# A change to a kernel

A Trainium2 kernel in Tile. Each change is traced through the code before it is run; then its result is given, and at the end why.

## The inputs

From the reference program:

~~~python
D_MODEL = 1024
BATCH = 1
SEQ = 1024
DEPTH = 2
GRID_W = 64
CTX_LEN = 256
DEEPNORM_ALPHA = (2 * DEPTH) ** 0.25
DEEPNORM_BETA = (8 * DEPTH) ** -0.25
LN_EPS = 1e-6
N_EVEN = (DEPTH + 1) // 2
N_ODD = DEPTH // 2
GLA_HEADS = 4
GLA_DK = 64
GLA_DV = 128
GLA_QK_W = GLA_HEADS * GLA_DK
GLA_V_W = GLA_HEADS * GLA_DV
GLA_GATE_RANK = 16
GLA_TAU = 16.0
GLA_CHUNK = 64
MLA_HEADS = 8
MLA_NOPE = 64
MLA_ROPE = 32
MLA_V = 64
MLA_Q_RANK = 256
MLA_KV_RANK = 128
MLA_V_W = MLA_HEADS * MLA_V
MLA_SCALE = (MLA_NOPE + MLA_ROPE) ** -0.5
ROPE_BASE = 10000.0
Q_BLOCK = 128
FNET_GROUPS = 4
FNET_GROUP_CH = 128
FNET_W = FNET_GROUPS * FNET_GROUP_CH
SGU_GROUPS = 4
SGU_GROUP_CH = 128
SGU_W = SGU_GROUPS * SGU_GROUP_CH
SGU_CHUNK = 128
EVEN_IN_SIZES = (GLA_QK_W, GLA_QK_W, GLA_V_W, 2 * GLA_GATE_RANK, GLA_V_W,
                 MLA_Q_RANK, MLA_KV_RANK, MLA_ROPE, MLA_V_W)
ODD_IN_SIZES = (FNET_W, FNET_W, SGU_W, SGU_W, SGU_W)
EVEN_OUT_IN = GLA_V_W + MLA_V_W
def setup_inputs(seed: int = 0) -> dict:
    key = jax.random.key(seed)
    ks = iter(jax.random.split(key, 24))
    nrm = lambda shape, scale: jax.random.normal(next(ks), shape, jnp.float32) * scale
    D = D_MODEL
    return {
        "x": nrm((BATCH, SEQ, D), 1.0),
        "c": nrm((BATCH, D), 1.0),
        "ctx": nrm((BATCH, CTX_LEN, D), 1.0),
        "c_ctx": nrm((D,), 1.0),
        "ada_w": nrm((DEPTH, D, 3 * D), D ** -0.5),
        "ada_b": nrm((DEPTH, 3 * D), 0.02),
        "post_ln_g": 1.0 + nrm((DEPTH, D), 0.02),
        "post_ln_b": nrm((DEPTH, D), 0.02),
        "even_w_in": nrm((N_EVEN, D, sum(EVEN_IN_SIZES)), D ** -0.5),
        "gla_w2": nrm((N_EVEN, 2, GLA_GATE_RANK, GLA_QK_W), GLA_GATE_RANK ** -0.5),
        "gla_b": nrm((N_EVEN, 2, GLA_QK_W), 0.1),
        "gla_norm_g": 1.0 + nrm((N_EVEN, GLA_DV), 0.02),
        "mla_q_norm_g": 1.0 + nrm((N_EVEN, MLA_Q_RANK), 0.02),
        "mla_w_uq": nrm((N_EVEN, MLA_Q_RANK, MLA_HEADS * (MLA_NOPE + MLA_ROPE)), MLA_Q_RANK ** -0.5),
        "mla_kv_norm_g": 1.0 + nrm((N_EVEN, MLA_KV_RANK), 0.02),
        "mla_w_ukv": nrm((N_EVEN, MLA_KV_RANK, MLA_HEADS * (MLA_NOPE + MLA_V)), MLA_KV_RANK ** -0.5),
        "even_w_out": nrm((N_EVEN, EVEN_OUT_IN, D), EVEN_OUT_IN ** -0.5 * DEEPNORM_BETA),
        "odd_w_in": nrm((N_ODD, D, sum(ODD_IN_SIZES)), D ** -0.5),
        "sgu_w": nrm((N_ODD, SGU_GROUPS, SGU_CHUNK, SGU_CHUNK), SGU_CHUNK ** -0.5),
        "sgu_b": 1.0 + nrm((N_ODD, SGU_GROUPS, SGU_CHUNK), 0.1),
        "odd_w_out": nrm((N_ODD, ODD_OUT_IN, D), ODD_OUT_IN ** -0.5 * DEEPNORM_BETA),
    }
def setup_inputs(seed=0):
    import zlib
    import numpy as np
    out = dict(_drawn_inputs(seed))
    spreads = {}
    factors = {'ctx': 6.571,
     'c_ctx': 3.327,
     'ada_b': 4.256,
     'gla_b': 7.918,
     'gla_norm_g': 33.499,
     'mla_q_norm_g': 8.0,
     'mla_w_uq': 3.881,
     'mla_kv_norm_g': 8.0,
     'sgu_b': 5.474}
    for name, (base, spread) in spreads.items():
        noise = np.random.default_rng([zlib.crc32(name.encode()), seed]).standard_normal(out[name].shape)
        drawn = base * np.exp(spread * noise) if base else spread * noise
        out[name] = __import__('jax').numpy.asarray(drawn.astype(out[name].dtype))
    for name, factor in factors.items():
        out[name] = (out[name] * factor).astype(out[name].dtype)
    return out
~~~

## The kernel

This version passes the check below. Parts that the changes do not touch are left out, as marked.

~~~python
from contextlib import ExitStack
import itertools
import math
import numpy as np
import concourse.bass as bass
import concourse.tile as tile
from concourse import mybir
from concourse.masks import make_identity
from concourse._compat import with_exitstack
F32 = mybir.dt.float32
F32R = mybir.dt.float32r
I32 = mybir.dt.int32
AF = mybir.ActivationFunctionType
ALU = mybir.AluOpType
AX = mybir.AxisListType
PSUM = bass.MemoryType.PSUM
P = 128
D = 1024
N = 1024
L = 256
KD = D // P
NT = N // P
ALPHA = 4.0 ** 0.25
EPS = 1e-6
MLA_SCALE = 96.0 ** -0.5
def f32(ap):
    return ap.bitcast(F32)
class Weights:
    def __init__(self, k, items, ahead=1):
        self.k, self.items, self.ahead, self.q = k, list(items), ahead, []
    def fill(self, n):
        while self.items and len(self.q) < n:
            self.q.append(self.k.weight(*self.items.pop(0)))
    def next(self):
        self.fill(1 + self.ahead)
        return self.q.pop(0)
def weave(*streams):
    live = [[g, t, 0.0] for g, t in streams]
    while live:
        s = min(live, key=lambda z: z[2] / z[1])
        try:
            d = next(s[0])
            s[2] += d
            yield d
        except StopIteration:
            live.remove(s)
def chain(*gens):
    for g in gens:
        yield from g
def lull(t):
    yield t
def scaled(gen, f):
    for d in gen:
        yield d * f
def run(g):
    for _ in g:
        pass
class K:
    def __init__(self, ctx, tc, A, out, dbg):
        self.ctx, self.tc, self.nc, self.A, self.out, self.dbg = ctx, tc, tc.nc, A, out, dbg or {}
    def D(self, name, ap):
        if name in self.dbg:
            self.nc.sync.dma_start(self.dbg[name], ap)
    def b4(self, dt=F32, shape=(P, 1024), name="b4"):
        return self.big.tile(list(shape), dt, tag="b4", name=name)
    def w2(self, shape=(P, 512), dt=F32, name="w"):
        return self.wk.tile(list(shape), dt, tag="w", name=name)
    def bank(self, name="ps"):
        return self.ps.tile([P, 512], F32, tag="bank", name=name)
    SETS = {AF.Exp: "natural_log_exp_and_others", AF.Ln: "natural_log_exp_and_others",
# ... lines 71 to 84 left out
    act_set, act_run, act_load = None, (), None
    gla_done = cq_done = mg_done = False
    def order(self, a, b):
        self.tc.add_manual_dep(a.ins, b.ins.name, mybir.DependencyInfo(mybir.DependencyClass.NoSync, mybir.DependencyReason.DATA), reason="act tables")
    def split(self, src, shape, hi=None, lo=None, alloc=None, hi_eng="act", lo_eng=None):
        alloc = alloc or self.b4
        hi = alloc(F32R, shape, name="hi") if hi is None else hi
        lo = alloc(F32R, shape, name="lo") if lo is None else lo
        if hi_eng == "act":
            self.nc.scalar.copy(out=hi, in_=src)
        elif hi_eng == "pool":
            self.nc.gpsimd.tensor_scalar(out=hi, in0=src, scalar1=1.0, scalar2=1.0, op0=ALU.mult, op1=ALU.mult)
        else:
            self.nc.vector.tensor_copy(out=hi, in_=src)
        (lo_eng or self.nc.vector).tensor_tensor(out=lo, in0=src, in1=f32(hi), op=ALU.subtract)
        return hi, lo
    def mm3(self, out, lhs, rhs, start, stop):
        t = self.nc.tensor
        t.matmul(out, lhs[0], rhs[0], start=start, stop=False)
        t.matmul(out, lhs[0], rhs[1], start=False, stop=False)
        t.matmul(out, lhs[1], rhs[0], start=False, stop=stop)
    def weight(self, src, shape, hi_eng="act", lo_eng=None):
        raw = self.b4(F32, shape, name="wraw")
        self.nc.sync.dma_start(raw, src)
        return self.split(raw, shape, hi_eng=hi_eng, lo_eng=lo_eng)
    def proj_steps(self, w, h, evac, width=512, n=N, first=0):
        for s in range(first, n, width):
            ps = self.bank()
            for k in range(KD):
                lhs = (w[0][:, k, :], w[1][:, k, :])
                rhs = (h[0][k][:, s:s + width], h[1][k][:, s:s + width])
                self.mm3(ps[:, :width], lhs, rhs, k == 0, k == KD - 1)
                if k % 2 and k < KD - 1:
                    yield 1.3 * width / 512
            evac(ps, s)
            yield 1.3 * width / 512
    def proj(self, *a, **kw):
        for _ in self.proj_steps(*a, **kw):
            pass
    def lr_stack(self, ps, st, n):
        self.nc.scalar.copy(out=st[0:32], in_=ps[64:96, :n])
        self.nc.scalar.copy(out=st[64:96], in_=ps[64:96, :n])
        self.nc.vector.tensor_tensor(out=st[32:64], in0=ps[64:96, :n], in1=f32(st[0:32]), op=ALU.subtract)
    def move(self, out, in_):
        self.nc.sync.dma_start(f32(out), f32(in_))
    def spill(self, name, rows=P, cols=N):
        return self.dr.tile([rows, cols], F32, name=name)
    def to_dram(self, dst, func=None, scale=1.0):
        def ev(ps, s, n=512):
            t = self.w2((P, n), name="ev")
            self.nc.scalar.copy(out=t, in_=ps[:, :n])
            self.nc.scalar.dma_start(dst[:, s:s + n], t)
        return ev
    def rstd_small(self, var, nm):
        nc = self.nc
        r = self.sm.tile([P, nm], F32, tag="rstd", name="rstd")
        nc.gpsimd.tensor_scalar(out=r, in0=var, scalar1=EPS, scalar2=0.0, op0=ALU.add, op1=ALU.add)
        nc.gpsimd.tensor_tensor(out=r, in0=r, in1=self.mhalf[:, 0:nm], op=ALU.pow)
        return r
    def ln_stats(self, x, neg=True):
        nc = self.nc
        st = self.sm.tile([P, 2, 6], F32, tag="bnst", name="bnst")
        for i in range(2):
            nc.vector.bn_stats(out=st[:, i, :], in_=x[:, i * 512:(i + 1) * 512])
        mv = self.sm.tile([P, 2], F32, tag="bnmv", name="bnmv")
# ... lines 150 to 153 left out
        nm = self.sm.tile([P, 1], F32, tag="nm", name="nm")
        nc.gpsimd.tensor_scalar(out=nm, in0=mv[:, 0:1], scalar1=r, scalar2=-1.0, op0=ALU.mult, op1=ALU.mult)
        return r, nm
def consts(k):
    nc, A = k.nc, k.A
    c = k.cpool
    k.ident = c.tile([P, P], F32, name="ident")
    make_identity(nc, k.ident)
    k.eps_c = c.tile([P, 1], F32, name="eps_c")
    nc.vector.memset(k.eps_c, EPS)
    k.one_c = c.tile([P, 2], F32, name="one_c")
    nc.vector.memset(k.one_c, 1.0)
    k.mhalf = c.tile([P, 32], F32, name="mhalf")
    nc.vector.memset(k.mhalf, -0.5)
    k.ones = c.tile([P, P], F32, name="ones")
    nc.vector.memset(k.ones, 1.0)
def load_norm(k, src):
    nc = k.nc
    xt = k.b4(name="xt")
    nc.sync.dma_start(xt, src)
    r, nm = k.ln_stats(xt)
    nc.scalar.activation(out=xt, in_=xt, func=AF.Identity, scale=r, bias=nm)
    return xt
def modulation(k, j, which, cB, name, queue, bufs=None):
    aw = k.b4(name="aw")
    queue.dma_start(aw, k.A["ada0"][which, j])
    o = k.sm.tile([P, 1], F32, tag=f"{name}{which}", name=name, bufs=bufs)
    k.nc.vector.tensor_tensor_reduce(out=aw, in0=aw, in1=cB, scale=1.0, scalar=k.ab[:, j, which:which + 1],
                                     op0=ALU.mult, op1=ALU.add, accum_out=o)
    return o
def silu_rows(k, c):
    nc = k.nc
    row, o = k.b4(F32, (1, D), name="crow"), k.b4(name="cB")
    nc.sync.dma_start(row, c)
    k.act(row, row, AF.Silu)
    for s in range(0, D, 512):
        ps = k.bank()
        nc.tensor.matmul(ps, k.ones[0:1, :], row[:, s:s + 512], start=True, stop=True)
        nc.scalar.copy(out=o[:, s:s + 512], in_=ps)
    return o
T_CKV, T_KR, T_GK, T_GQ, T_CQ, T_GG, T_MG = 0, 1, 2, 4, 6, 8, 12
FIRST = (T_GQ, T_GQ + 1, T_GK, T_GK + 1, T_KR, T_CKV)
ORDER = "m w w r m w w r m w r m m x r x x x r m C s r s m s s r s s s s"
PLO, DVEV, REST_CONSTS = (2, 4), (2, 4), T_KR
def startup(k, context):
    nc, A = k.nc, k.A
    cB = silu_rows(k, A["c"])
    small = k.cpool.tile([P, 156], F32, name="small")
# ... lines 202 to 207 left out
    tiles, ws, mods = FIRST, [], []
    h = ([], [])
    later = []
    def catch_up():
        while later:
            later.pop(0)()
    def weight():
        n = len(ws)
        raw, hi, lo = k.b4(F32, (P, KD, P), name="wraw"), k.b4(F32R, (P, KD, P), name="hi"), k.b4(F32R, (P, KD, P), name="lo")
        nc.sync.dma_start(raw, A["we"][tiles[n]])
        nc.scalar.copy(out=hi, in_=raw)
        ws.append((hi, lo))
        eng = nc.gpsimd if n in PLO else nc.vector
        eng.tensor_tensor(out=lo, in0=raw, in1=f32(hi), op=ALU.subtract)
        catch_up()
        for j in range(len(h[0])):
            products(n, j)
    def mod():
        j = len(mods)
        mods.append([])
        for w in range(2):
            mods[j].append(modulation(k, j, w, cB, f"mod{j}", nc.sync, 1))
            catch_up()
    def affine(out, in_, j):
        sh, sc = mods[j]
        if out is not in_:
            nc.scalar.activation(out=out, in_=in_, func=AF.Identity, scale=sc, bias=sh)
        else:
            nc.gpsimd.tensor_scalar(out=out, in0=in_, scalar1=sc, scalar2=sh, op0=ALU.mult, op1=ALU.add)
    def part(j, x, o):
        hi, lo = h[0][j][:, o:o + 512], h[1][j][:, o:o + 512]
        nc.scalar.copy(out=hi, in_=x)
        sub = lambda: nc.vector.tensor_tensor(out=lo, in0=x, in1=f32(hi), op=ALU.subtract)
        if o:
            later.append(sub)
            return
        sub()
        for t in range(len(ws) if acc else 0):
            products(t, j)
    def ready(j, x):
        for z in h:
            z.append(k.b4(F32R, name="h"))
        part(j, x, 0)
    def products(t, j):
        cnt[t] += 1
        k.mm3(acc[t], (ws[t][0][:, j, :], ws[t][1][:, j, :]), (h[0][j][:, :512], h[1][j][:, :512]), cnt[t] == 1, cnt[t] == KD)
    def second(j):
        ps = k.bank()
        for i in range(4):
            nc.tensor.transpose(ps[:, i * P:(i + 1) * P], xs[i][:, j * P:(j + 1) * P], k.ident)
        t = k.w2(name="x2")
        affine(t, ps, j)
        part(j, t, 512)
# ... lines 261 to 279 left out
    for e in ORDER.split():
# ... lines 281 to 295 left out
        else:
            evac = even_state(k)
            next(context)
    catch_up()
    for n, t in enumerate(tiles):
        evac[t](acc[n], 0)
    k.keep = dict(zip(tiles, ws))
    def rest():
        for t in tiles:
            if t == REST_CONSTS:
                gla_consts(k)
            yield from k.proj_steps(k.keep[t], h, evac[t], first=512)
            if t in (T_GQ, T_GQ + 1):
                del k.keep[t]
    return h, rest()
def startup_ctx(k, res):
    nc, A = k.nc, k.A
    ccB = k.b4(name="ccB")
    nc.sync.dma_start(ccB, A["c_ctx"].broadcast_to([P, D]))
    k.act(ccB, ccB, AF.Silu)
    cs = [load_norm(k, A["ctx"][i * P:(i + 1) * P, :]) for i in range(2)]
    yield 3.0
    for j in range(KD):
        sh, sc = (modulation(k, j, w, ccB, "modc", nc.sync) for w in range(2))
        if j % 4 == 0:
            hi, lo = k.b4(F32R, (P, 4, L), name="chi"), k.b4(F32R, (P, 4, L), name="clo")
        ps = k.bank()
        for i in range(2):
            nc.tensor.transpose(ps[:, i * P:(i + 1) * P], cs[i][:, j * P:(j + 1) * P], k.ident)
        t = k.w2((P, L), name="ct")
        nc.scalar.activation(out=t, in_=ps[:, :L], func=AF.Identity, scale=sc, bias=sh)
        res.append(k.split(t, None, hi=hi[:, j % 4, :], lo=lo[:, j % 4, :]))
        yield 3.0
def even_state(k):
    nc, A = k.nc, k.A
    k.ckvd = k.spill("ckvd", P, N + L)
    k.krd = k.spill("krd", 32, N + L)
    k.st = k.b4(F32R, name="lrst")
    nc.gpsimd.memset(f32(k.st[96:98, :]), 1.0)
    k.dup = {}
    cs = k.b4(F32, (64, N), name="cs")
    nc.sync.dma_start(cs[0:32, :], A["cos"][0:32, :])
    nc.sync.dma_start(cs[32:64, :], A["sin"][0:32, :])
    def ev(ps, s):
        o = slice(s, s + 512)
        k.lr_stack(ps, k.st[:, o], 512)
        t, r = k.w2((32, 512), name="krt"), k.w2((32, 512), name="krr")
        nc.vector.tensor_tensor(out=r, in0=ps[0:32, :], in1=cs[0:32, o], op=ALU.mult)
        nc.vector.tensor_tensor(out=t, in0=ps[32:64, :], in1=cs[32:64, o], op=ALU.mult)
        nc.vector.tensor_tensor(out=r, in0=r, in1=t, op=ALU.add)
        nc.gpsimd.dma_start(k.krd[:, o], r)
    return {T_KR: ev, T_GQ: dup_ev(k, "q", 0, 64 ** -0.5), T_GQ + 1: dup_ev(k, "q", 1, 64 ** -0.5),
            T_GK + 1: dup_ev(k, "k", 1, 1.0), T_GK: dup_ev(k, "k", 0, 1.0), T_CKV: k.to_dram(k.ckvd)}
CTX_T, FIRST_T, FILL, CTX_TILES = 19.0, 31.0, 2, (T_KR, T_GK, T_CKV, T_GK + 1)
def in_proj_a(k, h, hc, first, context, W):
    nc = k.nc
    run(weave((first, FIRST_T), (context, CTX_T)))
    hc = ([c[0] for c in hc], [c[1] for c in hc])
    def evc(ps, s):
        k.lr_stack(ps, k.stc, L)
        r = k.w2((32, L), name="krr")
        nc.scalar.copy(out=r, in_=ps[0:32, :L])
        nc.scalar.dma_start(k.krd[:, N:], r)
    def evk(p):
        def ev(ps, s):
            for hh in range(2):
                for d in range(2):
                    cp = nc.scalar.copy if d == hh else nc.vector.tensor_copy
                    cp(out=k.cx[64 * d:64 * d + 64, 2 * p + hh, :], in_=ps[64 * hh:64 * hh + 64, :L])
        return ev
    W.fill(FILL)
    evs = {T_GK + 1: evk(1), T_GK: evk(0), T_KR: evc, T_CKV: lambda ps, s: k.to_dram(k.ckvd)(ps, N, L)}
    for t in CTX_TILES:
        k.proj(k.keep.pop(t), hc, evs[t], width=L, n=L)
    k.gv = [None] * (NT // 2 + 1)
    def values():
        wv = [W.next() for _ in range(KD // 2)]
        for i in (NT, NT + 1, *range(NT)):
            src = h if i < NT else hc
            if i % 2 == 0:
                k.gv[i // 2] = k.b4(F32, (P, 2, 512), name="gv")
            ps = k.bank()
            o = slice((i % NT) * P, (i % NT) * P + P)
            for kk in range(KD):
                k.mm3(ps, (src[0][kk][:, o], src[1][kk][:, o]),
                      (wv[kk // 2][0][:, kk % 2, :], wv[kk // 2][1][:, kk % 2, :]), kk == 0, kk == KD - 1)
                if kk == 3:
                    yield 2.6
            nc.scalar.copy(out=k.gv[i // 2][:, i % 2, :], in_=ps)
            yield 2.6
    k.S = [dict() for _ in range(4)]
    run(weave((values(), 52.0), (chain(gla_a(k, 0, k.S[0]), rms_ckv(k), gla_a(k, 1, k.S[1])), 52.0)))
def dup_ev(k, nm, p, sc):
    def ev(ps, s):
        if s == 0:
            for hh in range(2):
                k.dup[nm, 2 * p + hh] = k.b4(name="dup")
        for hh in range(2):
            for d in range(2):
                o, x = k.dup[nm, 2 * p + hh][64 * d:64 * d + 64, s:s + 512], ps[64 * hh:64 * hh + 64, :]
                if d == hh or s:
                    k.nc.scalar.activation(out=o, in_=x, func=AF.Copy, scale=sc)
                else:
                    k.nc.vector.tensor_scalar(out=o, in0=x, scalar1=sc, scalar2=None, op0=ALU.mult)
    return ev
def even_weights(k):
    A = k.A
    T = lambda t: (A["we"][t], (P, KD, P))
    V = lambda i: (A["wgv"][i], (P, 2, 512))
    return ([V(i) for i in range(4)]
            + [T(T_CQ + t) for t in range(2)] + [T(T_MG + t) for t in range(4)] + [T(T_GG + t) for t in range(4)])
def in_proj_b(k, h, W):
    nc = k.nc
    k.cqd = [k.spill(f"cqd{t}") for t in range(2)]
    k.mgd = [k.spill(f"mgd{t}") for t in range(4)]
    k.ygd = [k.spill(f"ygd{t}") for t in range(4)]
    for d in k.cqd:
        yield from k.proj_steps(W.next(), h, k.to_dram(d))
    k.cq_done = True
    for d in k.mgd:
        yield from k.proj_steps(W.next(), h, k.to_dram(d))
    k.mg_done = True
    def gated(t):
        def ev(ps, s):
            assert k.gla_done
            g, o = k.w2(name="gg"), k.w2(name="ogr")
            nc.sync.dma_start(o, k.ogd[t][:, s:s + 512])
            k.act(g, ps, AF.Silu)
            nc.vector.tensor_tensor(out=g, in0=g, in1=o, op=ALU.mult)
            nc.gpsimd.dma_start(k.ygd[t][:, s:s + 512], g)
        return ev
    for t in range(4):
        yield from k.proj_steps(W.next(), h, gated(t))
# ... lines 429 to 444 left out
def gla_a(k, hd, S):
    nc = k.nc
    T = nc.tensor
    gl = [k.b4(F32R, (P, 8, P), name="ghl") for _ in range(2)]
    gc = k.w2((P, 2, 2, P), F32R, name="gc")
    for b, tiles in enumerate(((8, 9), (0, 1, 2, 3), (4, 5, 6, 7))):
# ... lines 451 to 465 left out
    for t in range(2):
        o = ps[:, t * 256:(t + 1) * 256]
        first = True
        for g in range(2):
            T.matmul(o, gc[:, g, t, :], k.cum[:, 256:512], start=first, stop=False)
            first = False
        oo = ps[:, t * 256 + t * P:t * 256 + t * P + P]
        T.matmul(oo, gc[:, 0, 1 - t, :], k.cum[:, 512:640], start=False, stop=False)
        T.matmul(oo, gc[:, 1, 1 - t, :], k.cum[:, 512:640], start=False, stop=True)
    ec = k.w2((P, L), name="ec")
    pv = ps.rearrange("p (t d c) -> p t d c", t=2, d=2)
# ... lines 477 to 488 left out
    s0 = k.sm.tile([P, P], F32, tag="sctx", name="sctx", bufs=2)
# ... lines 490 to 495 left out
    w = k.sm.tile([P, 17], F32, tag="gw", name="gw")
    hs = k.sm.tile([P, 2, 16], F32, tag="ghs", name="ghs")
    for b in range(4):
        ps = k.bank("pscum")
        for t in range(2):
            o = ps[:, t * 256:(t + 1) * 256]
            T.matmul(o, gl[0][:, 2 * b + t, :], k.cum[:, 0:256], start=True, stop=False)
            T.matmul(o, gl[1][:, 2 * b + t, :], k.cum[:, 0:256], start=False, stop=True)
        pv = ps.rearrange("p (t d c) -> p t d c", t=2, d=2)
        for e, sc in ((eP, 1.0), (eN, -1.0)):
# ... lines 506 to 517 left out
    rq = k.sm.tile([P, 16], F32, tag="grq", name="grq")
# ... lines 519 to 526 left out
    S.update(qd=qd, kd=kd, qh=qh, eN=eN, s0=s0, w=w)
    yield 4.0
def gla_b(k, hd, S):
    nc = k.nc
    T = nc.tensor
# ... lines 532 to 560 left out
            yield 1.5
    for b in range(2):
        pa = [k.bank("psatt") for _ in range(2)]
        for t in range(4):
            o = slice((4 * b + t) * P, (4 * b + t + 1) * P)
            for d in range(2):
                T.matmul(pa[d][:, t * P:(t + 1) * P], kd[64 * d:64 * d + 64, o], qd[64 * d:64 * d + 64, o], start=True, stop=True)
        att = k.att[:, b]
        for c in range(2):
            r = slice(64 * c, 64 * c + 64)
            v = [x[r].rearrange("p (t x) -> p t x", x=P)[:, :, r] for x in pa]
            m = lambda z: z[r].rearrange("p (o x) -> p o x", o=1).broadcast_to([64, 4, 64])
            nc.vector.tensor_tensor(out=att[r, :, r], in0=v[0], in1=m(k.m12), op=ALU.mult)
            nc.vector.copy_predicated(out=att[r, :, r], mask=m(k.mlow), data=v[1])
        yield 2.0
    yield 3.0
    for b in range(2):
        att = k.att[:, b]
        po = k.bank("pso")
        for t in range(4):
            i = 4 * b + t
            T.matmul(po[:, t * P:(t + 1) * P], k.gv[i // 2][:, i % 2, vs], att[:, t, :], start=True, stop=False)
            for c in range(2):
                ch = 2 * i + c
                T.matmul(po[:, t * P + 64 * c:t * P + 64 * c + 64], Tst[ch // 8][:, ch % 8, :], qh[:, ch * 64:ch * 64 + 64], start=False, stop=c == 1)
            if t == 1:
                yield 1.3
        sq = k.w2(name="sq")
        nc.scalar.activation(out=sq, in_=po, func=AF.Square)
        yield 2.0
        pv = k.bank("psvar")
        T.matmul(pv, k.ones, sq, start=True, stop=True)
        rs = sq
        k.act(rs, pv, AF.Ln, scale=1.0 / P, bias=k.eps_c)
        k.act(rs, rs, AF.Exp, scale=-0.5)
        og = k.w2(name="og")
        nc.vector.scalar_tensor_tensor(out=og, in0=po, scalar=k.gng, in1=rs, op0=ALU.mult, op1=ALU.mult)
        nc.gpsimd.dma_start(k.ogd[hd][:, b * 512:(b + 1) * 512], og)
        yield 2.0
GLA_T, RAMP, ADA_T = 150.0, 5.0, 45.0
def gla(k):
    k.ogd = [k.spill(f"ogd{i}") for i in range(4)]
    k.att = k.b4(F32, (P, 2, 4, P), name="att")
    k.nc.gpsimd.memset(k.att, 0.0)
    for hd in range(4):
        st = [(gla_b(k, hd, k.S[hd]), 24.0)]
        if hd < 2:
            st.append((gla_a(k, hd + 2, k.S[hd + 2]), 20.0))
        elif hd == 2:
            st.append((rms_cq(k), 12.0))
        yield from weave(*st)
    k.gla_done = True
def ada_rest(k):
    nc, A = k.nc, k.A
    k.gate, cols = [], []
    def finish(m, a):
        ps = k.bank()
        if m in (1, 2):
            for j in range(KD):
                nc.tensor.matmul(ps[:, 2 * j:2 * j + 2], a[:, j * P:(j + 1) * P], k.one_c, start=True, stop=True)
            o = k.cpool.tile([P, KD], F32, name=f"mod1_{m}")
            nc.vector.tensor_scalar(out=o, in0=ps[:, 0:2 * KD].rearrange("p (a b) -> p a b", b=2)[:, :, 0],
                                    scalar1=float(m == 2), scalar2=None, op0=ALU.add)
            cols.append(o)
        else:
            g = k.dr.tile([1, D], F32, name=f"gate{m}")
            for s in range(2):
                ps = k.bank() if s else ps
                nc.tensor.matmul(ps, k.ones, a[:, s * 512:(s + 1) * 512], start=True, stop=True)
                row = k.w2((1, 512), name="grow")
                nc.scalar.copy(out=row, in_=ps[0:1, :])
                nc.scalar.dma_start(g[:, s * 512:(s + 1) * 512], row)
            k.gate.append(g)
    before = None
    for m in range(4):
        a = k.b4(name="acc")
        nc.gpsimd.memset(a, 0.0)
        nc.sync.dma_start(a[0:1, :], A["ada_b1"][m:m + 1, :])
        for kt in range(KD):
            raw = k.b4(name="araw")
            nc.sync.dma_start(raw, A["ada1"][m, kt * P:(kt + 1) * P, :])
            nc.vector.scalar_tensor_tensor(out=a, in0=raw, scalar=k.sc[:, kt:kt + 1], in1=a, op0=ALU.mult, op1=ALU.add)
            yield 1.0
            if kt == 1 and before:
                finish(*before)
        before = m, a
    k.sh1, k.s1 = cols
    k.last_gate = lambda: finish(*before)
def rms_T(k, dr, o, rank):
# ... lines 650 to 672 left out
    for i, d in enumerate(dr):
# ... lines 674 to 676 left out
        nc.gpsimd.dma_start(d[:, o], xi)
def rms_ckv(k):
    for s, n in KBLK:
        yield from rms_T(k, [k.ckvd], slice(s, s + n), 128)
def rms_cq(k):
    assert k.cq_done
    for s in range(0, N, 512):
        yield from rms_T(k, k.cqd, slice(s, s + 512), 256)
        yield 3.0
NK = (N + L) // P
KBLK = ((0, 512), (512, 512), (1024, 256))
def cols(x, s, n):
    return x[0][:, s:s + n] if s < N else x[1][:, s - N:s - N + n]
def mla_ramp(k):
    nc, A = k.nc, k.A
    k.wq = []
    for i in range(2):
        k.wq.append(k.weight(A["wuq"][i], (P, 2, 512)))
        yield 0.5
    k.cqn = []
    for t in range(2):
        x = k.b4(name="cq")
        nc.sync.dma_start(x, k.cqd[t])
        k.cqn.append(k.split(x, (P, N)))
        yield 0.5
    x, xc = k.b4(name="ckvr"), k.w2((P, L), name="ckvx")
    nc.sync.dma_start(x, k.ckvd[:, 0:N])
    nc.sync.dma_start(xc, k.ckvd[:, N:])
    cx = k.b4(F32R, (P, 2, L), name="ckx")
    k.ckn = [(a, cx[:, i, :]) for i, a in enumerate(k.split(x, (P, N)))]
    k.split(xc, None, hi=cx[:, 0, :], lo=cx[:, 1, :])
    yield 1.0
    k.wkv = k.weight(A["wukv"], (P, 1024))
    yield 1.0
    k.ktx = k.b4(F32R, (P, 4, L), name="ktx")
    k.kt = [None, None]
    k.Q, k.R = [None] * 8, {}
    yield from mla_qr(k, 0)
    mla_keys(k, 0)
    yield 1.0
    yield from mla_qk(k, 0)
    yield from mla_prep(k, 0)
    assert k.mg_done
    for t in range(4):
        x = k.b4(name="mg")
        nc.sync.dma_start(x, k.mgd[t])
        k.act(x, x, AF.Silu)
        nc.scalar.dma_start(k.mgd[t], x)
        yield 0.5
# ... lines 726 to 763 left out
def mla_qk(k, hd):
    R = k.R
# ... lines 766 to 781 left out
def mla_prep(k, hd):
    nc = k.nc
    T = nc.tensor
    R = k.R
# ... lines 786 to 796 left out
    mx = k.sm.tile([P, 8, 3], F32, tag="mx", name="mx")
# ... lines 798 to 803 left out
    m8 = k.sm.tile([P, 8], F32, tag="m8", name="m8")
# ... lines 805 to 808 left out
    mr = k.sm.tile([8, P], F32R, tag="mr", name="mr", bufs=2)
# ... lines 810 to 812 left out
def mla(k):
    nc, A = k.nc, k.A
    T = nc.tensor
    V, Vl = [], []
    for j in range(NK):
        V.append(k.b4(F32R, name="V"))
# ... lines 819 to 829 left out
    def vhi(j, hd):
        return V[j][:, 96 * hd:96 * hd + 96]
    def vlo(j, hd):
        c = 64 * (hd % 4)
        return V[j][:, 768 + c:832 + c] if hd < 4 else Vl[j // 4][:, j % 4, c:c + 64]
    k.last_gate()
    k.mg, k.pq = [None] * 4, []
    def attend(hd):
# ... lines 838 to 845 left out
        def second(s, j):
# ... lines 847 to 849 left out
            hi, lo = pp.pop((s, j))
            T.matmul(a[0:96, :], vhi(j, hd), hi, start=j == 0, stop=False)
            T.matmul(a[0:64, :], vlo(j, hd), hi, start=False, stop=False)
            T.matmul(a[0:96, :], vhi(j, hd), lo, start=False, stop=j == NK - 1)
            if j == NK - 1:
                o = slice(s, s + 512)
# ... lines 856 to 861 left out
        for n, (s, j) in enumerate(steps):
            o = slice(s, s + 512)
            ps = k.bank("pss")
            kc = [cols(c, j * P, P) for c in kt]
            T.matmul(ps, kc[0], q[0][:, o], start=True, stop=False)
            T.matmul(ps, kc[0][0:96], q[1][0:96, o], start=False, stop=False)
            T.matmul(ps, kc[1][0:96], q[0][0:96, o], start=False, stop=True)
            p = k.w2(name="pexp")
            k.act(p, ps, AF.Exp, scale=MLA_SCALE)
# ... lines 871 to 883 left out
    for hd in range(8):
        st = [(attend(hd), 26.0)]
        if hd < 7:
# ... lines 887 to 890 left out
            if hd == 3:
                pre.insert(0, scaled(mla_qr(k, 4), 0.8))
                t += 4.2
            st.append((chain(*pre), PREP * t))
        if hd == 6:
            st.append((itertools.islice(ahead, EARLY), 2.5 * EARLY))
        if hd == 7:
            st.append((ahead, 2.5 * (8 - EARLY)))
        run(weave(*st))
PREP, LAG, MAXT, EARLY = 1.4, 5, 1.1, 2
LO_ENG = (0, 1)
# ... lines 902 to 918 left out
def out_weight(k, wsrc, j):
    raw = k.b4(name="owr")
    k.nc.sync.dma_start(raw, wsrc[j * P:(j + 1) * P, :])
    k.nc.gpsimd.tensor_tensor(out=raw, in0=raw, in1=k.ogate, op=ALU.mult)
    k.ow[j] = k.split(raw, (P, 1024))
def split_y(k, yt, j):
    for hf in range(2):
        hi, lo = k.b4(F32R, (P, 2, 512), name="yh"), k.b4(F32R, (P, 2, 512), name="yl")
        for e in range(2):
            k.oy[hf][j + e] = k.split(yt[e][:, hf * 512:hf * 512 + 512], None, hi=hi[:, e, :], lo=lo[:, e, :])
def out_proj(k, order, rest, layer, resid, done):
    nc, A = k.nc, k.A
    ps = {}
    def mm(i, js, first, last):
        o = slice((i % 4) * P, (i % 4) * P + P)
        for s in range(2):
            if first:
                ps[i, s] = k.bank("pso")
            for n, j in enumerate(js):
                yy, w = k.oy[i // 4][j], k.ow[j]
                c = slice(s * 512, (s + 1) * 512)
                k.mm3(ps[i, s], (yy[0][:, o], yy[1][:, o]), (w[0][:, c], w[1][:, c]), first and n == 0, last and n == len(js) - 1)
    def finish(i):
        x = resid(i)
        st = k.sm.tile([P, 2, 6], F32, tag="bnst", name="bnst")
# ... lines 944 to 947 left out
        mv = k.sm.tile([P, 2], F32, tag="bnmv", name="bnmv")
# ... lines 949 to 955 left out
    for i in range(3):
        mm(i, order[:4], True, False)
        yield
    rest()
    g, b = (load_rows(k, r) for r in (A["plg"][layer:layer + 1, :], A["plb"][layer:layer + 1, :]))
    for i in range(3):
        mm(i, order[4:], False, True)
        finish(i)
        yield
# ... lines 965 to 968 left out
def load_rows(k, src):
    t = k.b4(name="rowB")
    k.nc.sync.dma_start(t, src.broadcast_to([P, D]))
    return t
def even_tail(k, W):
    nc, A = k.nc, k.A
    k.x1 = [k.dr.tile([P, D], F32, name=f"x1_{i}") for i in range(NT)]
    def rest():
        for t in range(4, KD):
            out_weight(k, A["wo0"], t)
        for t in range(0, 4, 2):
            k.D("ym%d" % t, k.mg[t])
            k.D("ym%d" % (t + 1), k.mg[t + 1])
            split_y(k, k.mg[t:t + 2], 4 + t)
    def resid(i):
        x = k.b4(name="xr")
        nc.sync.dma_start(x, A["x"][i * P:(i + 1) * P, :])
        return x
    pend = {}
    def done(i, x, c):
        nc.gpsimd.dma_start(k.x1[i], x)
        k.D("x1_%d" % i, x)
        r, nm = k.ln_stats(x)
        pend[i] = k.b4(name="xn1")
        nc.scalar.activation(out=pend[i], in_=x, func=AF.Identity, scale=r, bias=nm)
    k.h1 = [[], []]
    def transposed(hf):
        for j in range(KD):
            if j % 2 == 0:
                hi, lo = k.b4(F32R, (P, 2, 512), name="h1h"), k.b4(F32R, (P, 2, 512), name="h1l")
            ps = k.bank()
            for t in range(4):
                nc.tensor.transpose(ps[:, t * P:(t + 1) * P], pend[4 * hf + t][:, j * P:(j + 1) * P], k.ident)
            hh = k.w2(name="h1")
            nc.scalar.activation(out=hh, in_=ps, func=AF.Identity, scale=k.s1[:, j:j + 1], bias=k.sh1[:, j:j + 1])
            k.h1[hf].append(k.split(hh, None, hi=hi[:, j % 2, :], lo=lo[:, j % 2, :], hi_eng="dve"))
            yield 0.65
    first = transposed(0)
    for n, _ in enumerate(out_proj(k, list(range(KD)), rest, 0, resid, done), 1):
        if n in TR0:
            run(itertools.islice(first, TR0[n]))
        if n == WN:
            W.fill(WF)
    return transposed(1)
T_U, T_SG, T_FG = 0, 4, 8
WF, WN = 2, 9
TR0, TR1 = {8: 4, 9: 4}, (12.0, 5.2)
DFT = {3: [(0, 0)], 4: [(1, 0), (0, 1)], 5: [(1, 1), (0, 2)], 6: [(1, 2), (0, 3)], 7: [(1, 3)]}
def natural_steps(k, w, half, evac):
    ps = [k.bank("psn") for _ in range(4)]
    for c in range(KD // 2):
        x = w(c)
        for t in range(4):
            o = slice(t * P, (t + 1) * P)
            for e in range(2):
                hh = k.h1[half][2 * c + e]
                k.mm3(ps[t], (hh[0][:, o], hh[1][:, o]), (x[0][:, e, :], x[1][:, e, :]), c + e == 0, 2 * c + e == KD - 1)
            if c == KD // 2 - 1:
                evac(4 * half + t, ps[t])
            yield 1.3
def proj1(k, w, evac):
    for s in range(2):
        ps = k.bank()
        for j in range(KD):
            k.mm3(ps, (w[0][:, j, :], w[1][:, j, :]), k.h1[s][j], j == 0, j == KD - 1)
        evac(ps, s * 512)
def odd_weights(k):
    A = k.A
    T = lambda t0: [(A["wd"][t], (P, KD, P)) for t in range(t0, t0 + 4)]
    N4 = lambda w: [(w[i], (P, 2, 512)) for i in range(KD // 2)]
    return N4(A["wf1"]) + N4(A["wv1"]) + T(T_U) + T(T_SG) + T(T_FG)
def odd(k, transposed, W):
    nc, A = k.nc, k.A
    T = nc.tensor
    f = [k.b4(F32, (P, 2, 512), name="f") for _ in range(NT // 2)]
    wf = []
    def wnext(c):
        if c == len(wf):
            wf.append(W.next())
        return wf[c]
    ev = lambda i, ps: nc.scalar.copy(out=f[i // 2][:, i % 2, :], in_=ps)
    run(weave((natural_steps(k, wnext, 0, ev), 20.8), (chain(lull(TR1[0]), transposed), TR1[0] + TR1[1])))
    odd_consts(k)
    run(natural_steps(k, wnext, 1, ev))
    del wf[:]
    W.fill(2)
    UR, UI = butterflies(k, f)
    del f
    X, fr = {}, []
    def dft(stage, g):
        if stage == 0:
            X[g] = dft_tokens(k, [z and z[:, g * P:(g + 1) * P] for z in UR], [z and z[:, g * P:(g + 1) * P] for z in UI])
        else:
            fr.append(dft_channels(k, X.pop(g)))
            k.D("fr%d" % g, fr[-1])
    wv = [W.next() for _ in range(KD // 2)]
    vg = [k.b4(F32, (P, 2, 512), name="vg") for _ in range(NT // 2)]
    mv = k.cpool.tile([P, NT * 4, 2], F32, name="vmv")
    for i in range(NT):
# ... lines 1068 to 1076 left out
        st = k.sm.tile([P, 4, 6], F32, tag="vst", name="vst")
# ... lines 1078 to 1080 left out
    rs = k.cpool.tile([P, NT * 4], F32, name="vrs")
# ... lines 1082 to 1098 left out
        def ev(ps, s):
            g = k.w2(name="gs")
            k.act(g, ps, AF.Silu)
            nc.vector.tensor_tensor(out=gu[t][:, s:s + 512], in0=gu[t][:, s:s + 512], in1=g, op=ALU.mult)
# ... lines 1103 to 1120 left out
        def ev(ps, s):
            g = k.w2(name="gs")
            k.act(g, ps, AF.Silu)
            nc.vector.tensor_tensor(out=fr[t][:, s:s + 512], in0=fr[t][:, s:s + 512], in1=g, op=ALU.mult)
        proj1(k, w, ev)
    return fr, gu
def odd_consts(k):
    nc, A = k.nc, k.A
    k.tw = [k.b4(name="tw") for _ in range(2)]
    for i in range(2):
        nc.sync.dma_start(k.tw[i], A["tw"][:, i])
    cs = k.b4(F32R, (P, 2, 256), name="ccss")
    k.ccss = k.split(k.tw[1][:, 768:], None, hi=cs[:, 0, :], lo=cs[:, 1, :])
    sg = k.b4(F32, (P, 8, P), name="sgu")
    k.sguw, k.sgub = sg[:, 0:4, :], sg[:, 4:8, :]
    nc.sync.dma_start(k.sguw, A["sguw"])
    nc.sync.dma_start(k.sgub.rearrange("p a b -> p (a b)"), A["sgub"].broadcast_to([P, 512]))
def butterflies(k, f):
    V = k.nc.vector
# ... lines 1140 to 1161 left out
def dft_tokens(k, R, I):
    T = k.nc.tensor
# ... lines 1164 to 1167 left out
    for r in range(1, 4):
        o = ps[r // 2][:, 256 * (r % 2):256 * (r % 2) + 256]
        T.matmul(o, R[r], w(512 * r - 256, 256), start=True, stop=False)
        T.matmul(o, I[r], w(512 * r, 256), start=False, stop=True)
    x = [k.b4(F32R, (P, 2, 512), name="fx") for _ in range(2)]
    parts = lambda z, n: z.rearrange("p (r i j) -> p r i j", i=2, j=n)
# ... lines 1174 to 1179 left out
def dft_channels(k, x):
    V = k.nc.vector
    cc, ss = ([z[:, c:c + P] for z in k.ccss] for c in (0, P))
    xs = lambda i, n: [z[:, i, 0:n] for z in x]
    a, b, e = [k.bank("psfo") for _ in range(3)]
    k.mm3(b, ss, xs(1, 512), True, True)
    k.mm3(a, cc, xs(0, 512), True, True)
    k.mm3(e[:, 0:2], cc, xs(1, 2), True, True)
    bs = k.w2(name="fs")
    k.nc.scalar.copy(out=bs, in_=b)
    o = k.b4(name="fr")
    ov = o.rearrange("p (j r) -> p r j", r=8)
    V.tensor_copy(out=ov[:, 0, 0:1], in_=a[:, 0:1])
    V.tensor_copy(out=ov[:, 0, 64:65], in_=e[:, 0:1])
    rj = lambda z: z[:, 128:512].rearrange("p (r j) -> p r j", r=3)
    for out, s, op in ((ov[:, 1:4, :], rj, ALU.subtract), (ov[:, 7:4:-1, ::-1], rj, ALU.add),
                       (ov[:, 4, 0:64], lambda z: z[:, 64:128], ALU.subtract), (ov[:, 4, :63:-1], lambda z: z[:, 64:128], ALU.add),
                       (ov[:, 0, 1:64], lambda z: z[:, 1:64], ALU.subtract), (ov[:, 0, :64:-1], lambda z: z[:, 1:64], ALU.add)):
        V.tensor_tensor(out=out, in0=s(a), in1=s(bs), op=op)
    return o
def odd_tail(k, fr):
    nc, A = k.nc, k.A
    def rest():
        for t in range(4):
            if t % 2 == 0:
                split_y(k, fr[t:t + 2], t)
            out_weight(k, A["wo1"], t)
    def resid(i):
        x = k.b4(name="xr")
        nc.sync.dma_start(x, k.x1[i])
        return x
    run(out_proj(k, [4, 5, 6, 7, 0, 1, 2, 3], rest, 1, resid, lambda i, x, c: nc.sync.dma_start(k.out[i * P:(i + 1) * P, c], x[:, c])))
@with_exitstack
def hybrid(ctx: ExitStack, tc, A, out, dbg=None):
    k = K(ctx, tc, A, out, dbg)
    pool = lambda name, bufs=1, **kw: tc.tile_pool(name=name, bufs=bufs, **kw)
    enter = ctx.enter_context
    k.cpool, k.sm = enter(pool("const")), enter(pool("small", 4))
    k.ps = enter(pool("ps", 8, space=PSUM))
    k.dr = enter(pool("dram", 1, space=bass.MemoryType.DRAM))
    k.wk, k.big = enter(pool("work", 8)), enter(pool("big", 45))
    consts(k)
    W = Weights(k, even_weights(k))
    hc = []
    context = startup_ctx(k, hc)
    h, first = startup(k, context)
    in_proj_a(k, h, hc, first, context, W)
    run(weave((in_proj_b(k, h, W), 103.0), (chain(gla(k), scaled(mla_ramp(k), RAMP)), GLA_T + RAMP * 30), (ada_rest(k), ADA_T)))
    mla(k)
    W = Weights(k, odd_weights(k))
    transposed = even_tail(k, W)
    fr, gu = odd(k, transposed, W)
    for i in range(8):
        k.D("y%d" % i, (fr + gu)[i])
    odd_tail(k, fr)
def layout(inp):
    f = lambda n: np.asarray(inp[n])
    A = {}
    A["x"] = f("x")[0]
    A["ctx"] = f("ctx")[0]
    A["c"], A["c_ctx"] = f("c").reshape(1, D), f("c_ctx").reshape(1, D)
    cc = f("c")[0].reshape(KD, P).T
    ab = f("ada_b")
    ab0 = ab[0, :2048].reshape(2, KD, P).transpose(2, 1, 0).reshape(P, 16)
    aw = f("ada_w")
    A["ada0"] = aw[0][:, :2048].reshape(D, 2, KD, P).transpose(1, 2, 3, 0)
    W = f("even_w_in")[0]
    offs = np.cumsum([256, 256, 512, 32, 512, 256, 128, 32, 512])[:-1]
    gq, gk, gv, lr, gg, cq, ckv, kr, mg = np.split(W, offs, 1)
    sw = (np.arange(32) + 16) % 32
    we = np.concatenate([ckv, kr, kr[:, sw], lr, lr, gk, gq, cq, gg, mg], 1)
    tileT = lambda w: w.reshape(KD, P, -1, P).transpose(2, 1, 0, 3)
    A["we"] = tileT(we)
    A["wgv"] = gv.reshape(KD // 2, 2, P, 512).transpose(0, 2, 1, 3)
    inv = (10000.0 ** (-np.arange(8, dtype=np.float32) / np.float32(8))).astype(np.float32)
    t = np.arange(N)
    ang = np.concatenate([(t // 64).astype(np.float32)[:, None] * inv, (t % 64).astype(np.float32)[:, None] * inv], -1)
    co, si = np.cos(ang.astype(np.float64)).T, np.sin(ang.astype(np.float64)).T
    A["cos"] = np.tile(co, (8, 1)).astype(np.float32)
    A["sin"] = np.tile(np.concatenate([-si, si]), (4, 1)).astype(np.float32)
    w2, gb = f("gla_w2")[0], f("gla_b")[0]
    wz = np.zeros((P, 4, 2, 64), np.float32)
    for rep in range(3):
        for d in range(2):
            wz[32 * rep + 16 * d:32 * rep + 16 * d + 16, :, d, :] = w2[d].reshape(16, 4, 64)
    for d in range(2):
        wz[96:98, :, d, :] = gb[d].reshape(4, 64)
# ... lines 1267 to 1269 left out
    same = (s // 64) == (t // 64)
    cm = 64 * (t // 64) + 31
    cf = np.where(same, (s <= t) * 1.0 - (s <= cm) * 1.0, 0.0)
    cb = np.where(same, (s >= t) * 1.0 - (s >= cm + 1) * 1.0, 0.0)
    A["cum"] = (np.concatenate([cf, cb, (s > t) * 1.0, (s < t) * 1.0, np.ones((P, P))], 1) / 16).astype(np.float32)
    s, t = np.arange(P)[:, None] % 64, np.arange(64)[None, :]
    m12 = ((s <= t) * 1.0 + (s == t) * 1.0).astype(np.float32)
    mlow = (s > t).astype(np.float32)
    mlag = np.concatenate([f("mla_q_norm_g")[0].reshape(2, P), f("mla_kv_norm_g")[0].reshape(1, P)]).T
    uq = f("mla_w_uq")[0].reshape(256, 8, 96)
    un, ur, us = uq[:, :, :64], uq[:, :, 64:], uq[:, :, 64:][:, :, sw]
    uq = np.stack([un.reshape(256, 512), np.concatenate([ur.reshape(256, 256), us.reshape(256, 256)], 1)])
    A["wuq"] = uq.reshape(2, 2, P, 512).transpose(0, 2, 1, 3)
    ukv = f("mla_w_ukv")[0].reshape(P, 8, 128)
    A["wukv"] = np.concatenate([ukv[:, :, :64].reshape(P, 512), ukv[:, :, 64:].reshape(P, 512)], 1)
    A["wo0"] = f("even_w_out")[0]
    A["wo1"] = f("odd_w_out")[0]
    A["plg"], A["plb"] = f("post_ln_g"), f("post_ln_b")
    A["ada1"] = np.stack([aw[0][:, 2048:], aw[1][:, :1024], aw[1][:, 1024:2048], aw[1][:, 2048:]])
    A["ada_b1"] = np.stack([ab[0][2048:], ab[1][:1024], ab[1][1024:2048], ab[1][2048:]])
    wf, wfg, wu, wv, wsg = np.split(f("odd_w_in")[0], 5, 1)
    A["wd"] = tileT(np.concatenate([wu, wsg, wfg], 1))
    A["wf1"], A["wv1"] = (w.reshape(KD // 2, 2, P, 512).transpose(0, 2, 1, 3) for w in (wf, wv))
    A["sguw"] = f("sgu_w")[0].transpose(2, 0, 1)
    A["sgub"] = f("sgu_b")[0].reshape(1, 512)
    i = np.arange(P)
    ph = 2 * np.pi * (i[:, None] * i[None, :] % P) / P
    tw = []
    for r, n in ((0, 64), (4, 64), (1, P), (2, P), (3, P)):
        th = 2 * np.pi * (i[:, None] * (8 * np.arange(n) + r)[None, :] % N) / N
        co, si = np.cos(th), np.sin(th)
        if r == 0:
            si[:, 0] = (-1.0) ** i
        tw += [co, si] if r % 4 == 0 else [co, si, -si, co]
    tw = np.concatenate(tw, 1) / math.sqrt(N * P)
    A["tw"] = np.concatenate([tw, np.cos(ph), np.sin(ph)], 1).reshape(P, 2, N).astype(np.float32)
    A["small"] = np.concatenate([cc, ab0, m12, mlow, f("gla_norm_g")[0].reshape(P, 1), mlag], 1)
    return {n: np.ascontiguousarray(v) for n, v in A.items()}
def kernel(**inputs):
    import concourse.bacc as bacc
    from concourse.bass_utils import run_bass_kernel_spmd
    arrays = layout(inputs)
    nc = bacc.Bacc("TRN2", target_bir_lowering=False, num_devices=1)
    A = {n: nc.dram_tensor(n, v.shape, F32, kind="ExternalInput").ap() for n, v in arrays.items()}
    out = nc.dram_tensor("out", (N, D), F32, kind="ExternalOutput").ap()
    with tile.TileContext(nc) as tc:
        hybrid(tc, A, out)
    r = run_bass_kernel_spmd(nc, [arrays], core_ids=[0])
    return r.results[0]["out"].reshape(1, N, D)
~~~

## The check

Each version is built for the chip and then run in the instruction-level simulator with its race detector on. The run must end, and the outputs must be finite and agree with the reference within bounds. A version can fail by a data race, a semaphore race, a deadlock, NaN or inf, wrong values, a read of memory that it has not written, or a refusal by the build. The simulator fills memory that was never written with NaN and refuses most reads of bytes that still belong to an earlier tile. Tile gives a tile its slot at its first write; tiles of one tag take their slots in the order in which the code first writes them, while other ready work may be reordered; a deadlock over slots is found when the kernel is built. The race detector takes semaphore waits and drains, with what follows from them, as order. Queue order serves between TensorE's matmuls and transposes, except in the row-tile case below; on another engine it does not order a compute instruction's write after an earlier compute instruction's read, whatever the distance. It also counts as data races, when nothing orders them, two engines on one PSUM bank and 32-partition quadrant, reads included; two matmuls from different row tiles of one tiling mode into one bank and quadrant; and two Pool instructions in which different Q7 cores both read or both write the same 16 partitions, the cores being counted from each operand's start partition. A wait on an engine's compute instruction covers its earlier compute instructions. Most reads of SBUF or PSUM bytes last written under another tensor's name are refused, padding included.

## Change 1, to the kernel above

~~~diff
--- before.py
+++ after.py
@@ -347,7 +347,7 @@
     return {T_KR: ev, T_GQ: dup_ev(k, "q", 0, 64 ** -0.5), T_GQ + 1: dup_ev(k, "q", 1, 64 ** -0.5),
             T_GK + 1: dup_ev(k, "k", 1, 1.0), T_GK: dup_ev(k, "k", 0, 1.0), T_CKV: k.to_dram(k.ckvd)}
 CTX_T, FIRST_T, FILL, CTX_TILES = 19.0, 31.0, 2, (T_KR, T_GK, T_CKV, T_GK + 1)
-def in_proj_a(k, h, hc, first, context, W):
+def in_proj_a(k, h, hc, first, context, W, ada):
     nc = k.nc
     run(weave((first, FIRST_T), (context, CTX_T)))
     hc = ([c[0] for c in hc], [c[1] for c in hc])
@@ -384,7 +384,8 @@
             nc.scalar.copy(out=k.gv[i // 2][:, i % 2, :], in_=ps)
             yield 2.6
     k.S = [dict() for _ in range(4)]
-    run(weave((values(), 52.0), (chain(gla_a(k, 0, k.S[0]), rms_ckv(k), gla_a(k, 1, k.S[1])), 52.0)))
+    run(weave((values(), 52.0), (chain(gla_a(k, 0, k.S[0]), rms_ckv(k), gla_a(k, 1, k.S[1])), 52.0),
+              (itertools.islice(ada, ADA_EARLY), ADA_EARLY)))
 def dup_ev(k, nm, p, sc):
     def ev(ps, s):
         if s == 0:
@@ -597,7 +598,7 @@
         nc.vector.scalar_tensor_tensor(out=og, in0=po, scalar=k.gng, in1=rs, op0=ALU.mult, op1=ALU.mult)
         nc.gpsimd.dma_start(k.ogd[hd][:, b * 512:(b + 1) * 512], og)
         yield 2.0
-GLA_T, RAMP, ADA_T = 150.0, 5.0, 45.0
+GLA_T, RAMP, ADA_T, ADA_EARLY = 150.0, 5.0, 12.0, 24
 def gla(k):
     k.ogd = [k.spill(f"ogd{i}") for i in range(4)]
     k.att = k.b4(F32, (P, 2, 4, P), name="att")
@@ -1217,14 +1218,15 @@
     k.cpool, k.sm = enter(pool("const")), enter(pool("small", 4))
     k.ps = enter(pool("ps", 8, space=PSUM))
     k.dr = enter(pool("dram", 1, space=bass.MemoryType.DRAM))
-    k.wk, k.big = enter(pool("work", 8)), enter(pool("big", 45))
+    k.wk, k.big = enter(pool("work", 8)), enter(pool("big", 48))
     consts(k)
     W = Weights(k, even_weights(k))
     hc = []
     context = startup_ctx(k, hc)
     h, first = startup(k, context)
-    in_proj_a(k, h, hc, first, context, W)
-    run(weave((in_proj_b(k, h, W), 103.0), (chain(gla(k), scaled(mla_ramp(k), RAMP)), GLA_T + RAMP * 30), (ada_rest(k), ADA_T)))
+    ada = ada_rest(k)
+    in_proj_a(k, h, hc, first, context, W, ada)
+    run(weave((in_proj_b(k, h, W), 103.0), (chain(gla(k), scaled(mla_ramp(k), RAMP)), GLA_T + RAMP * 30), (ada, ADA_T)))
     mla(k)
     W = Weights(k, odd_weights(k))
     transposed = even_tail(k, W)
@@ -1309,7 +1311,7 @@
     import concourse.bacc as bacc
     from concourse.bass_utils import run_bass_kernel_spmd
     arrays = layout(inputs)
-    nc = bacc.Bacc("TRN2", target_bir_lowering=False, num_devices=1)
+    nc = bacc.Bacc("TRN2", target_bir_lowering=False, num_devices=1, dynamic_dma_scratch_size=8192)
     A = {n: nc.dram_tensor(n, v.shape, F32, kind="ExternalInput").ap() for n, v in arrays.items()}
     out = nc.dram_tensor("out", (N, D), F32, kind="ExternalOutput").ap()
     with tile.TileContext(nc) as tc:
~~~

### Trace

1. The diff, hunk by hunk.
 - `in_proj_a` gains a parameter `ada`.
 - Its last `weave` gains a third stream, `itertools.islice(ada, ADA_EARLY)` with weight 24. It touches tag "b4" (`acc`, `araw`), tag "w" (`grow`), tag "bank", the const tile `mod1_1`, and the `gate0` DRAM row.
 - `ADA_T` goes from 45.0 to 12.0, and `ADA_EARLY = 24` is new.
 - The "big" pool goes from 45 to 48 slots.
 - `ada = ada_rest(k)` is made once, passed to `in_proj_a`, and passed again to the later `weave`.
 - `Bacc` gets `dynamic_dma_scratch_size=8192`.

2. Space, in bytes per partition. Every printed b4 shape has at most 1024 four-byte columns, so a slot is 4096 and 48 of them take 196608. The work pool is 8 × 2048 = 16384. Together that is 212992. The Trainium skill's SBUF page gives 224 KiB active less a 16 KiB descriptor scratch. If the new argument sets that scratch to 8 KiB, about 221,000 remain and about 8,000 are left for "const" and "small".

3. Const, rounded up to 32 bytes: ident 512, eps_c 32, one_c 32, mhalf 128, ones 512, small 640 (156 × 4 = 624), mod1_1 and mod1_2 64, vmv 256, vrs 128. The sum is 2304.
 Small, with four slots unless told otherwise: bnst 256, bnmv 128, nm 128, rstd 128 at width 1, sixteen one-slot mod tags 512, modc0 and modc1 256, sctx 2 × 512 = 1024, gw 4 × 96 = 384, ghs 512, grq 256, mx 384, m8 128, mr 1024, vst 384. The sum is 5504.
 The two come to 7808, or 8192 if `rstd` is ever 32 wide. The 7808 fit in about 8,000, with about 200 bytes to spare; 8192 would not. Unseen lines could hold another small tile; `gla_consts` is among them. On the printed allocations it fits.

4. Does the halved scratch starve the Pool queue? Printed Pool DMAs such as `nc.gpsimd.dma_start(k.x1[i], x)` move 128 contiguous rows, and the `krd` store moves 32 rows of 2 KiB. No printed transfer has many short runs. The skill's hang page blames a carveout overflow on complex patterns, and none of these is one. Nothing printed fills the ring.

5. Does the generator split cleanly? `ada_rest` yields 4 × 8 = 32 times.
 - Trip 1: m=0, kt=0. The accumulator is cleared, row 0 is loaded, `araw` is loaded, and the product is added.
 - Trip 9: m=1, kt=0, with `before = (0, a)`.
 - Trip 11 first resumes past the kt=1 yield and runs `finish(0, a)`; the matching resume for m=2 runs `finish(1, a)`.
 - Trip 24 stops at the yield of m=2, kt=7.
 `islice` stops at its count without pulling a 25th value, so nothing is lost. The later `weave` resumes there, sets `before = (2, a)`, runs m=3 over eight yields, and ends by setting `k.sh1, k.s1` and `k.last_gate`. `cols` receives m=1 and then m=2, the order `k.sh1, k.s1 = cols` expects.

6. Are the inputs ready at the earlier place? `k.one_c` and `k.ones` are written in `consts`. `A["ada1"]` and `A["ada_b1"]` are inputs. `k.sc` is not defined in a printed line; startup's omitted lines sit beside the `small` tile, whose first eight columns hold `cc`. The previous position also came after `startup`, and `in_proj_a` runs nothing printed that makes `k.sc`. `k.gate` is created inside `ada_rest` at its first step. `ADA_EARLY` is a module name read at call time, after its definition.

7. Could the third stream reorder the other two? `weave` takes the smallest `z[2] / z[1]`, and a third entry changes neither ratio of the other two. `values()` against the gla chain keeps its sequence, and so does `in_proj_b` against `gla`. The asserts on `cq_done`, `gla_done` and `mg_done` therefore see the same relative progress.

8. Could slots deadlock? `in_proj_a` is crowded: h holds 16, dup 8, value weights 8, the next queued weight 2, gv up to 5, context 4 at first, plus constants and gla state. Part of that is unseen, but the old pool of 45 sufficed without ada.
 Ada's own need is the old accumulator through kt=1, the new one, and one `araw`. An `araw` has its only reader issued before the yield. When another stream asks for a slot, ada therefore needs at most two; when ada asks for its raw, the total is three. 45 + 3 = 48, exactly the enlargement. If releases followed Python names, `before` and the old `raw` would last longer, giving a fourth. The language describes a release depending on a tile's accessors, which favours three.
 In the later weave ada has only m=3 left, with the resumed accumulator also live, and the same bound of three holds over the passing demand.

9. Banks: `finish` takes one bank, or two in turn for the gate, each evacuated in the same call with no yield. `values()` holds one across a yield and gla_a takes its own. A wait on the eight slots is always met by evacuations already written. Tile orders TensorE writes and ScalarE or VectorE reads per bank, so no new pair is unordered. `grow` is likewise transient in the eight "w" slots: its reader is the scalar-queue DMA issued right after it.

10. Values and races: the accumulator's memset, row DMA and in-place `scalar_tensor_tensor` form a tracked chain on one tile. All operands are SBUF fp32 starting at partition 0, legal for VectorE, with no accumulation flag across groups. The fp32 order of additions is unchanged, so the numbers stay the same. `k.act` is not called by ada, so the table bookkeeping does not move.

11. Weighing: no race, uninitialised read or arithmetic change follows from the printed code. The riskiest new demand is the 48-slot pool, closed narrowly by 212992 + 7808 ≤ about 221,000. Next is the accumulator held across crowded `in_proj_a`, covered by the three extra slots. Residual risk is a build refusal over space or a slot cycle in unseen lines. The forecast is that it passes.

Verdict before the run: it passes the check (chance of passing: 77 in 100).

### Result

The version passed the check. It also gave the right result on a Trainium2 chip.

## Why change 1 passed

A near version deadlocked:

~~~text
DeadlockException: Deadlock detected!
Tile ghl_1541 (needed by I-1567, InstTensorTensor from kernel.py::99) is waiting for a slot of tag 'b4' of pool 'big' (bufs=45); all of that tag's slots are held by acc_1391, cum_890, cx_887, dup_654, dup_655, dup_660, dup_661, dup_666, dup_667, dup_672, dup_673, eN_1285, eP_1284, ghl_1540, gv_1152, gv_1299, gv_1415, h_207, h_208, h_259, h_260, h_305, h_306, h_348, h_349, h_400, h_401, h_462, h_463, h_537, h_538, h_594, h_595, hi_1007, hi_1013, hi_1136, hi_1142, hi_1148, lo_1008, lo_1014, lo_1137, lo_1143, lo_1149, lrst_494, wzst_885.
If the tiles on a line above must be live at the same time, raise bufs= for their tag or give some of them another tag.
[cut]
~~~

From that version to this one:

~~~diff
--- before.py
+++ after.py
@@ -1219,5 +1219,5 @@
     k.ps = enter(pool("ps", 8, space=PSUM))
     k.dr = enter(pool("dram", 1, space=bass.MemoryType.DRAM))
-    k.wk, k.big = enter(pool("work", 8)), enter(pool("big", 45))
+    k.wk, k.big = enter(pool("work", 8)), enter(pool("big", 48))
     consts(k)
     W = Weights(k, even_weights(k))
@@ -1312,5 +1312,5 @@
     from concourse.bass_utils import run_bass_kernel_spmd
     arrays = layout(inputs)
-    nc = bacc.Bacc("TRN2", target_bir_lowering=False, num_devices=1)
+    nc = bacc.Bacc("TRN2", target_bir_lowering=False, num_devices=1, dynamic_dma_scratch_size=8192)
     A = {n: nc.dram_tensor(n, v.shape, F32, kind="ExternalInput").ap() for n, v in arrays.items()}
     out = nc.dram_tensor("out", (N, D), F32, kind="ExternalOutput").ap()
~~~

The change could most easily have broken at the "b4" slots during `in_proj_a`. There `(itertools.islice(ada, ADA_EARLY), ADA_EARLY)` adds a live accumulator to a phase that already holds h, dup, gv, split weights and the gla tiles. The line that keeps it right is `enter(pool("big", 48))`.

The near version, with 45 slots, shows what that line prevents. Its message lists 45 holders, `acc_1391` among them, and `ghl_1541` finds no slot. Sixteen h, eight dup, five hi, five lo, three gv and eight others (acc, cum, cx, eN, eP, ghl_1540, lrst, wzst) make the 45. `ghl_1541` is the second of the pair made by `gl = [k.b4(F32R, (P, 8, P), name="ghl") for _ in range(2)]`. Without the accumulator one slot would have been free for it at that point; that is arithmetic on the list, not run.

The three added slots cost 3 × 4096 = 12288 bytes per partition. `dynamic_dma_scratch_size=8192` likely makes room for them: the skill's SBUF page gives 224 KiB less a 16 KiB scratch, that is 212992 bytes, and 48 × 4096 + 8 × 2048 alone equals that. The rule that tiles of one tag share `bufs` slots comes from Tile, and the message confirms it.

The trace in hindsight. Step 8 decided it, with step 2 supplying the space: 45 slots for the old demand plus up to three for ada. The near message confirms that the accumulator sits among the holders and that 45 is too few; it does not show that three is the least number. Steps 2 and 3 recount correctly: 196608 + 16384 = 212992, and 2304 + 5504 = 7808. Steps 3, 6 and 8 rested on left-out lines for small tiles, `k.sc` and the gla state; step 2 guessed at the new argument's effect. The pass settles those doubts for the build and the simulator, and the chip run gave the right result. A size of 45 with the smaller scratch, or 48 with the old scratch, was not run.

To carry over. When work that holds tiles of a shared tag is moved into an earlier, crowded phase, count the tiles live there against `bufs`, including one held across yields. Then add the enlarged pool in bytes against the space left after the DMA scratch.
